# A change to a kernel

A Trainium2 kernel in raw Bass. Each change is traced through the code before it is run; then its result is given, and at the end why.

## The inputs

From the reference program:

~~~python
D_MODEL = 1024
BATCH = 1
SEQ = 128
DEPTH = 2
DEC_BATCH = 1
DEC_SEQ = 256
PAST_LEN = 128
GRID_W = 64
N_EVEN = (DEPTH + 1) // 2
N_ODD = DEPTH // 2
D_A = D_MODEL // 2
D_B = D_MODEL // 2
B_GROUPS = 4
CHUNK = 128
D_EVEN_IN = 3 * D_A + 2 * D_B
D_C = D_MODEL // 4
C_GROUPS = 4
C_GW = D_C // C_GROUPS
N_HEADS = 12
QK_NOPE = 64
QK_ROPE = 32
V_DIM = 64
Q_LORA = 384
KV_LORA = 256
D_ODD_IN = D_C + Q_LORA + KV_LORA + QK_ROPE
ROPE_BASE = 10000.0
Q_BLOCK = 128
N_GROUPS_MOE = 4
EXPERTS_PER_GROUP = 4
N_EXPERTS = N_GROUPS_MOE * EXPERTS_PER_GROUP
TOP_K = 2
D_EXPERT = 256
EPS = 1e-6
MOD_SCALE = 0.5
kernel_name = "hybrid_diffusion_prefix_step"
~~~

The reference program's inputs, by name, type and shape:

~~~text
x_prompt: float32 [1, 128, 1024]
x_sample: float32 [1, 256, 1024]
cache_ckv: float32 [1, 1, 128, 256]
cache_kpe: float32 [1, 1, 128, 32]
c: float32 [1, 1024]
c_ctx: float32 [1024]
mod_w: float32 [2, 1024, 6144]
mod_b: float32 [2, 6144]
norm1_g: float32 [2, 1024]
norm2_g: float32 [2, 1024]
ev_w_in: float32 [1, 1024, 2560]
ev_conv_w: float32 [1, 3, 512]
ev_sgu_norm_g: float32 [1, 512]
ev_sgu_w: float32 [1, 4, 128, 128]
ev_sgu_b: float32 [1, 4, 128]
ev_w_out: float32 [1, 1024, 1024]
od_w_in: float32 [1, 1024, 928]
od_q_norm_g: float32 [1, 384]
od_w_uq: float32 [1, 384, 1152]
od_kv_norm_g: float32 [1, 256]
od_w_ukv: float32 [1, 256, 1536]
od_w_out: float32 [1, 1024, 1024]
moe_wg: float32 [2, 1024, 4]
moe_bg: float32 [2, 4]
moe_we: float32 [2, 1024, 4, 4]
moe_be: float32 [2, 4, 4]
moe_w1: float32 [2, 16, 1024, 256]
moe_w3: float32 [2, 16, 1024, 256]
moe_w2: float32 [2, 16, 256, 1024]
final_norm_g: float32 [1024]
~~~

## The kernel

This version passes the check below. Parts that the changes do not touch are left out, as marked.

~~~python
from contextlib import ExitStack
# ... lines 2 to 7 stand in the diff
P = 128
D = 1024
DC = D // P
TILES = 3
T = TILES * P
# ... lines 13 to 16 left out
QL, KVL, DCF = 384, 256, 256
Z_Q, Z_KV, Z_PE, Z_END = DCF, DCF + QL, DCF + QL + KVL, DCF + QL + KVL + ROPE
# ... lines 19 to 29 stand in the diff
            ev_w_in, ev_conv_w, ev_sgu_norm_g, ev_sgu_w, ev_sgu_b, ev_w_out, od_w_in, od_q_norm_g,
# ... lines 31 to 38 stand in the diff
                sems[name] = ctx.enter_context(nc.semaphore(name))
# ... lines 40 to 50 stand in the diff
        xn = sb("xn", [P, TILES, D])
        yT = sb("yT", [P, DC, T])
        mrow = [sb(f"mrow{l}", [P, 3, 512]) for l in range(2)]
        ga = sb("ga", [P, 2, D])
        cst = sb("cst", [P, C_END])
        condraw = sb("condraw", [P, 2, DC])
        cs32 = sb("cs32", [P, DC, 32])
        modcol = [sb(f"modcol{l}", [P, 3, DC, 2, 2]) for l in range(2)]
        scg = [sb(f"scg{l}", [P, 2, DC, 2]) for l in range(2)]
        gcol = sb("gcol", [P, 2, 2, DC])
        minus_half = sb("minus_half", [P, 1])
        ss = sb("ss", [P, 2 * TILES])
        rstd = sb("rstd", [P, 2 * TILES])
        convw = sb("convw", [P, 3, 4])
        sgug = sb("sgug", [P, 4])
        qg = sb("qg", [P, 3])
# ... lines 67 to 78 stand in the diff
        pr = scratch(1920, 384)
        cv = scratch(2304, 384)
        sguw = scratch(2688, 512).rearrange("p (g n) -> p g n", g=4)
# ... lines 82 to 98 left out
        pinv = scratch(9832, 3, OB)
        ktmp = scratch(9840, 64, OB).rearrange("p (k n) -> p k n", k=4)
        qnT = hT[:, 0:3, :]
# ... lines 102 to 111 stand in the diff
        def probs(t):
            return pr_s[:, (0, P, P + T)[t]:(P, P + T, P + 2 * T)[t]]
# ... lines 114 to 124 stand in the diff
            cursor[0] = s0 + n
# ... lines 126 to 132 stand in the diff
            loads.append((s0, src, shape, waits))
        def mod_items(l, i, limit=NSLOT):
# ... lines 135 to 137 left out
                     (DC, 512), ("mod_mm", 3 * l + i + 1), limit)
        def expert_places(l):
# ... lines 140 to 146 stand in the diff
            s0 = landed[name][0]
            return pool[:, s0 * SLOT:s0 * SLOT + a * b].rearrange("p (a b) -> p a b", a=a)
        mod_items(0, 0)
        for name, at, used in (("v", 2048, ("v_mm", 3)), ("gate_c", 512, ("conv_mm", 4)), ("xa", 1024, ("conv_mm", 4)),
                               ("gate_b", 0, ("conv_mm", 4)), ("u", 1536, ("sgu_mm", 4))):
# ... lines 152 to 157 left out
        places = [expert_places(0)]
# ... lines 159 to 172 left out
        def arrived(eng, name):
            s0, value = landed[name]
            eng.wait_ge(S(f"slot{s0}"), value)
        class Chain:
            def __init__(self, eng, name):
                self.eng, self.sem, self.n, self.turn, self.per = eng, S(name), 0, None, 0
            def link(self, ins):
                self.n += 1
                ins.then_inc(self.sem, 1)
                self.eng.wait_ge(self.sem, self.n if self.turn is None else self.turn * self.per + self.n)
# ... lines 183 to 187 left out
        def norm_columns(l, w):
            i, v = ((0, 0), (1, 1))[w]
# ... lines 190 to 205 stand in the diff
                s, w = 3 * u + k, (moe_w1, moe_w3, moe_w2)[k]
                sp.dma_start(pool[:, s * SLOT:(s + 1) * SLOT],
                             w[l, bass.ds(e, 1)].rearrange("a (p c) n -> p (a c n)", p=P)).then_inc(S(f"slot{s}"), 16)
            def experts(l):
# ... lines 210 to 229 stand in the diff
            for n in range(split, len(loads)):
# ... lines 231 to 233 left out
        def _(gps):
# ... lines 235 to 240 stand in the diff
                gps.wait_ge(S(name + "_ss"), n)
# ... lines 242 to 253 stand in the diff
                root("qc", t + 1, t, QL)
# ... lines 255 to 260 stand in the diff
        def _(act):
            a_ = nc.scalar
            ch = Chain(act, "act_chain")
            def row(src, n):
# ... lines 265 to 272 left out
            for dst, src in early:
                act.dma_start(dst, src).then_inc(S("early"), 16)
# ... lines 275 to 291 left out
            for dst, src in late:
                act.dma_start(dst, src).then_inc(S("late"), 16)
# ... lines 294 to 296 left out
            def squares(name, ready, dst, src, out):
                act.wait_ge(S(ready[0]), ready[1])
                a_.activation(dst, src, ACT.Square, accum_out=out).then_inc(S(name + "_ss"), 1)
# ... lines 300 to 311 left out
            def router_exps(l):
                act.wait_ge(*L(l, "gdiff", 1))
# ... lines 314 to 336 stand in the diff
                    a_.activation(ga[:, n // 2, (n % 2) * 512:(n % 2 + 1) * 512], ps[:, 6 + n % 2, :], ACT.Copy) \
# ... lines 338 to 340 left out
            a_.activation(cs32[:, :, 0:2], condraw[:, :, :].rearrange("p r c -> p c r"), ACT.Silu).then_inc(S("cs32"), 1)
            norm_squares("early", 16 * N_EARLY)
            norm_evacuate(0, 0)
            for t in range(TILES):
# ... lines 345 to 350 stand in the diff
            act.wait_ge(S("sgu_tr"), 1)
            a_.activation(sguT, ps[:, 1, :].rearrange("p (g n) -> p g n", g=4), ACT.Copy).then_inc(S("sguT"), 1)
# ... lines 353 to 358 stand in the diff
            norm_squares("x2", 0)
            norm_evacuate(1, 0)
            for t in range(TILES):
                act.wait_ge(S("z_mm"), 2 * t + 2)
                ch.link(a_.activation(z[:, t, 512:Z_END], ps[:, 2 * t + 1, 0:Z_END - 512], ACT.Copy))
                act.sem_inc(S("z_high"), 1)
# ... lines 365 to 369 left out
            for cc in range(3):
                act.wait_ge(S("qn_tr"), cc + 1)
                a_.activation(qnT[:, cc, :], ps[:, cc, 0:T], ACT.Copy, scale=qg[:, cc:cc + 1]).then_inc(S("qnT"), 1)
# ... lines 373 to 377 left out
            for h in range(NH):
                act.wait_ge(S("k_mm"), h + 1)
                a_.activation(kT[0:NOPE, h % 2, :], ps[0:NOPE, 0, :], ACT.Copy).then_inc(S("kT"), 1)
                act.wait_ge(S("nmax"), h + 1)
                for t in range(TILES):
                    s_ap, p_ap = scores(t), probs(t)
                    ins = a_.activation(p_ap, s_ap, ACT.Exp, bias=nmax[:, t:t + 1], scale=SCALE,
                                        accum_out=psum_of[:, t:t + 1])
                ins.then_inc(S("probs"), 1)
# ... lines 387 to 392 stand in the diff
            gate_rows(1, 1)
            norm_squares("x2", TILES)
# ... lines 395 to 401 left out
        def _(dve):
            v_ = nc.vector
            ch = Chain(dve, "dve_chain")
            link = ch.link
            def mod_round(l, i):
# ... lines 407 to 409 left out
                v_.tensor_tensor(mrow[l][:, i, :], ps[:, 7, :], mrow[l][:, i, :], ALU.add).then_inc(S("mod_row"), 1)
                dve.wait_ge(*L(3 * l + i, "mod_cmm", 1))
                link(v_.tensor_copy(modcol[l][:, i].rearrange("p c v r -> p (c v r)"), ps[:, 6, 0:4 * DC]))
                dve.sem_inc(S("mod_col"), 1)
# ... lines 414 to 418 left out
            def normalise(k):
                for t in range(TILES):
                    dve.wait_ge(*L(k, "norm_root", t + 1))
                    v_.tensor_scalar(xn[:, t, :], x[:, t, :], rstd[:, t:t + 1], None, ALU.mult).then_inc(S("norm_xn"), 1)
# ... lines 423 to 431 left out
            def project_out(l):
                dve.wait_ge(*L(2 * l + 0, "gate_rows", 4))
                for t in range(TILES):
# ... lines 435 to 438 left out
                    v_.tensor_tensor(x[:, t, :], x[:, t, :], xn[:, t, :], ALU.add).then_inc(S("x1"), 1)
            def first_of(dst, values, top):
                b = (P, TILES, 4)
                link(v_.tensor_tensor(R["cand"], values, top.broadcast_to(b), ALU.is_equal))
                link(v_.tensor_tensor(R["cand"], R["cand"], first.broadcast_to(b), ALU.mult))
                link(v_.tensor_reduce(R["cmax"], R["cand"], AX, ALU.max))
                link(v_.tensor_tensor(dst, R["cand"], R["cmax"].broadcast_to(b), ALU.is_equal))
            def router(l):
                b, b44 = (P, TILES, 4), (P, TILES, 4, 4)
                dve.wait_ge(*L(l, "router_mm", 1))
                link(v_.tensor_tensor(R["logits"], ps[:, 6, 0:TILES * 20].rearrange("p (t n) -> p t n", t=TILES),
                                      rb[:, l, :].unsqueeze(1).broadcast_to((P, TILES, 20)), ALU.add))
                glog, elog = R["logits"][:, :, 0:NG], R["logits"][:, :, NG:].rearrange("p t (g e) -> p t g e", g=NG)
                link(v_.tensor_reduce(R["gmax"], glog, AX, ALU.max))
                v_.tensor_tensor(R["gdiff"], glog, R["gmax"].broadcast_to(b), ALU.subtract).then_inc(S("gdiff"), 1)
# ... lines 454 to 460 left out
                v_.tensor_tensor(R["ediff"], R["top2"], R["top1"], ALU.subtract).then_inc(S("ediff"), 1)
                first_of(R["hot2"], R["rest"], R["top2"])
                dve.wait_ge(*L(l, "gexp", 1))
                link(v_.tensor_reduce(R["gsum"], R["gexp"], AX, ALU.add))
                dve.wait_ge(*L(l, "eexp", 1))
# ... lines 466 to 501 stand in the diff
            norm_evacuate(0, 0)
            for t in range(TILES):
                dve.wait_ge(S("v_root"), t + 1)
                v_.tensor_scalar(vn[:, t, :], ps[:, t, :], rstd[:, 3 + t:4 + t], None, ALU.mult).then_inc(S("vn"), 1)
            dve.wait_ge(S("late"), 16 * (N_LATE + 4))
            for j in range(4):
# ... lines 508 to 512 left out
                dve.sem_inc(S("gated"), 1)
# ... lines 514 to 519 left out
                v_.tensor_tensor(yT[:, j, :], cv, ps[:, b2, 0:T], ALU.mult).then_inc(S("y_conv"), 1)
            for g in range(4):
# ... lines 522 to 527 left out
                dve.sem_inc(S("y_sgu"), 1)
            mod_round(0, 1)
            project_out(0)
# ... lines 531 to 537 stand in the diff
            normalise(2)
# ... lines 539 to 542 left out
            for t in range(TILES):
                dve.wait_ge(S("qc_root"), t + 1)
                v_.tensor_scalar(z[:, t, Z_Q:Z_KV], z[:, t, Z_Q:Z_KV], rstd[:, t:t + 1], None, ALU.mult).then_inc(S("qn"), 1)
# ... lines 546 to 548 left out
            def rotate(dst, src, t, tmp):
                shape = tuple(src.shape[:-2]) + (8,)
# ... lines 551 to 570 left out
            dve.sem_inc(S("kpe"), 1)
# ... lines 572 to 602 left out
            dve.sem_inc(S("q_rot"), 1)
            for kt in range(4):
                dve.wait_ge(S("v2_mm"), kt + 1)
                v_.tensor_copy(vv[:, kt, :], bank2((6, 3)[kt % 2], NH * VD)).then_inc(S("vv"), 1)
            def head_probs_out(h):
# ... lines 608 to 612 left out
                v_.tensor_copy(prT, bank2(4, 7 * P)).then_inc(S("pT"), 1)
            def head_out(h):
                dve.wait_ge(S("o_mm"), h + 1)
                v_.tensor_tensor(o[:, :, h * VD:(h + 1) * VD], ps[:, 6 + h % 2, 0:3 * VD].rearrange("p (t n) -> p t n", t=3),
                                 pinv.unsqueeze(2).broadcast_to((P, 3, VD)), ALU.mult).then_inc(S("o_out"), 1)
            dve.wait_ge(S("new_kv"), 32)
            for h in range(NH):
                dve.wait_ge(S("qT_tr"), h + 1)
                v_.tensor_copy(qT[0:QH, h % 2, :], ps[0:QH, 1, 0:T]).then_inc(S("qT"), 1)
# ... lines 622 to 627 left out
                v_.tensor_scalar(nmax, nmax, -SCALE, None, ALU.mult).then_inc(S("nmax"), 1)
# ... lines 629 to 633 left out
            for t in range(TILES):
                dve.wait_ge(S("o_tr"), t + 1)
                v_.tensor_copy(yT[:, 2:DC, t * P:(t + 1) * P], bank2(2 * t, 6 * P).rearrange("p (k n) -> p k n", k=6)) \
                    .then_inc(S("y_att"), 1)
            project_out(1)
# ... lines 639 to 645 stand in the diff
            for t in range(TILES):
                dve.wait_ge(*L(4, "norm_root", t + 1))
                v_.scalar_tensor_tensor(xn[:, t, :], x[:, t, :], rstd[:, t:t + 1], finalg, ALU.mult, ALU.mult) \
                    .then_inc(S("y"), 1)
        @block.tensor
        def _(pe):
            mm, tr = nc.tensor.matmul, nc.tensor.transpose
# ... lines 653 to 673 left out
            def wait_hT(l, w, n=TILES):
                pe.wait_ge(*L(2 * l + w, "norm_hT_act", n))
                pe.wait_ge(*L(2 * l + w, "norm_hT_dve", n))
            def gate_rows(l, k):
                i, v = ((1, 0), (2, 1))[k]
                for n in range(4):
                    r, half = n // 2, n % 2
                    if n >= 2:
                        pe.wait_ge(*L(2 * l + k, "gate_rows", n - 1))
                    at = 64 * v + 32 * half + r
                    mm(ps[:, 6 + n % 2, :], ident[:, at:at + 1].broadcast_to((P, P)), mrow[l][:, i, :], start=True, stop=True) \
                        .then_inc(S("gate_rows_mm"), 1)
            def project_out(l, parts):
                for t in range(TILES):
                    for n in range(2):
                        for k in range(DC):
                            ins = mm(ps[:, 2 * t + n, :], yT[:, k, t * P:(t + 1) * P],
                                     weight(parts[k // 4], 4, D)[:, k % 4, n * 512:n * 512 + 512], start=k == 0, stop=k == DC - 1)
# ... lines 692 to 748 stand in the diff
            wait_hT(0, 0)
# ... lines 750 to 773 left out
            for g in range(4):
                bs, bu = (1, 4)[g % 2], (2, 3)[g % 2]
# ... lines 776 to 793 left out
            pe.wait_ge(*L(0, "gate_rows", 4))
# ... lines 795 to 801 stand in the diff
            mod_round(1, 0)
# ... lines 803 to 831 left out
            for cc in range(2):
                for kt in range(4):
                    src = ckv[:, cc::2] if kt == 1 else z[:, (0, None, 1, 2)[kt], Z_KV + cc:Z_PE:2]
# ... lines 835 to 924 left out
            pe.wait_ge(*L(2, "gate_rows", 4))
# ... lines 926 to 932 stand in the diff
    import numpy as np
    out = np.zeros((P, C_END), np.float64)
    out[:, C_ID:C_ID + P] = np.eye(P)
    p = np.arange(P)
    gw = DCF // 4
    for at, n, tiles in ((C_CS1, P, 1), (C_CS2, 2 * P, 2)):
# ... lines 939 to 949 left out
    for t in range(2):
        tok = t * P + p
        for k, pos in enumerate((tok // GRID_W, tok % GRID_W)):
# ... lines 953 to 959 stand in the diff
       "od_w_uq", "od_kv_norm_g", "od_w_ukv", "od_w_out", "moe_wg", "moe_bg", "moe_we", "moe_be", "moe_w1",
       "moe_w3", "moe_w2", "final_norm_g"]
OUTS = [(1, P, D), (1, 2 * P, D), (1, 1, P, KVL), (1, 1, P, ROPE)]
# ... lines 963 to 974 left out
    for i, shape in enumerate(OUTS):
# ... lines 976 to 979 left out
~~~

## The check

Each version is built for the chip and then run in the instruction-level simulator with its race detector on. The run must end, and the outputs must be finite and agree with the reference within bounds. A version can fail by a data race, a semaphore race, a deadlock, NaN or inf, wrong values, a read of memory that it has not written, or a refusal by the build. The simulator fills memory that was never written with NaN and refuses most reads of bytes that still belong to an earlier tile.

## Change 1, to the kernel above

~~~diff
--- before.py
+++ after.py
@@ -2,6 +2,7 @@
 import concourse.bass as bass
 from concourse import mybir
 F32 = mybir.dt.float32
+I32 = mybir.dt.int32
 ALU = mybir.AluOpType
 ACT = mybir.ActivationFunctionType
 AX = mybir.AxisListType.X
@@ -19,11 +20,16 @@
 NE, NG, EPG, DE = 16, 4, 4, 256
 SLOT = 2048
 NSLOT = 12
-UNROLL = 4
-TURNS = NE // UNROLL
+HALF = P // 2
+PAIRS = NE // 2
+UNROLL = 2
+TURNS = PAIRS // UNROLL
+STEPS = PAIRS + (2 * T - PAIRS) // HALF + 1
+T_CUM, T_ALL, T_ROUNDS, T_END = 0, 8, 9, 17
 SCALE = float(QH) ** -0.5
 NEG = -3.0e38
-C_ID, C_CS1, C_CS2, C_CC, C_COS, C_SIN, C_FIRST, C_END = 0, 128, 384, 1408, 1664, 1696, 1728, 1732
+C_ID, C_CS1, C_CS2, C_CC, C_COS, C_SIN, C_FIRST = 0, 128, 384, 1408, 1664, 1696, 1728
+C_TRI, C_IOTA, C_TOK, C_HALF, C_ONE, C_END = 1732, 1860, 1988, 1991, 2007, 2008
 def cond_of(tile):
     return 0 if tile == 0 else 1
 def program(nc, x_prompt, x_sample, cache_ckv, cache_kpe, c, c_ctx, mod_w, mod_b, norm1_g, norm2_g,
@@ -31,8 +37,8 @@
             od_w_uq, od_kv_norm_g, od_w_ukv, od_w_out, moe_wg, moe_bg, moe_we, moe_be, moe_w1,
             moe_w3, moe_w2, final_norm_g, consts, y_prompt, y_sample, new_ckv, new_kpe):
     with ExitStack() as ctx:
-        def sb(name, shape):
-            return ctx.enter_context(nc.sbuf_tensor(name, shape, F32))
+        def sb(name, shape, dtype=F32):
+            return ctx.enter_context(nc.sbuf_tensor(name, shape, dtype))
         sems = {}
         def S(name):
             if name not in sems:
@@ -40,11 +46,12 @@
             return sems[name]
         TIMES = dict(mod_mm=1, mod_row=1, mod_cmm=1, mod_col=1, norm_root=3, norm_xn=3, norm_tr=3, norm_hT_act=3,
                      norm_hT_dve=3, norm_cols=1, gate_rows=4, gate_rows_mm=4, out_mm=6, x1=3, x2=3, router_mm=1,
-                     gdiff=1, gexp=1, ediff=1, eexp=1, up_mm=48, silu=48, hid=50, hid_tr=48, hidT=50, down_mm=48, acc=50)
+                     gdiff=1, gexp=1, ediff=1, eexp=1, h_tr=3, h_act=3, h_dve=3, mask=1, rank_mm=1, table=1, onehot=1,
+                     meta_mm=1, meta=1, pairs_done=1, y_rows=6 * 16)
         def L(k, name, n):
             return S(name), TIMES[name] * k + n
         RING = NSLOT * SLOT
-        pool = sb("pool", [P, RING + 8192])
+        pool = sb("pool", [P, RING + 8112])
         SCR = RING
         x = sb("x", [P, TILES, D])
         hT = sb("hT", [P, DC, T])
@@ -67,12 +74,16 @@
         wg = sb("wg", [P, 2, DC, NG])
         we = sb("we", [P, 2, DC, NE])
         rb = sb("rb", [P, 2, NG + NE])
-        gates = sb("gates", [P, TILES, NE])
-        rt = sb("rt", [P, 240])
+        idx = sb("idx", [P, STEPS], I32)
+        idx_now = sb("idx_now", [P, 1], I32)
+        slot_of = sb("slot_of", [P, 2 * TILES], I32)
+        table = sb("table", [P, T_END], I32)
+        h_rows = nc.dram_tensor("h_rows", (T, D), F32, kind="Internal").ap()
+        y_rows = nc.dram_tensor("y_rows", (STEPS * P, D), F32, kind="Internal").ap()
         ps = ctx.enter_context(nc.psum_tensor("ps", [P, 8, 512], F32))
         ident = cst[:, C_ID:C_ID + P]
         def scratch(at, n, base=SCR):
-            assert base + at + n <= RING + 8192
+            assert base + at + n <= RING + 8112
             return pool[:, base + at:base + at + n]
         vn = scratch(0, 1536).rearrange("p (t n) -> p t n", t=3)
         gcs = scratch(1536, 384)
@@ -102,10 +113,16 @@
         kvT = hT[:, 3:6, :].rearrange("p a b -> p (a b)")[:, 0:1024].rearrange("p (c n) -> p c n", c=2)
         fmid = [hT[:, :, :].rearrange("p a b -> p (a b)")[:, 2304:3072].rearrange("p (k n) -> p k n", k=2), qT]
         vv = xn[:, :, :].rearrange("p a b -> p (a b)").rearrange("p (t n) -> p t n", t=4)
-        acc = scratch(0, 3072).rearrange("p (t n) -> p t n", t=3)
-        sil = scratch(3072, 512).rearrange("p (b n) -> p b n", b=2)
-        hid = scratch(3584, 512).rearrange("p (b n) -> p b n", b=2)
-        hidT = scratch(4096, 512).rearrange("p (b c n) -> p b c n", b=2, c=2)
+        xg = scratch(0, D)
+        hTe = scratch(D, D)
+        ys = scratch(2 * D, D)
+        sil = scratch(3072, DE)
+        hid = scratch(3328, DE)
+        hidT = scratch(3584, DE).rearrange("p (c n) -> p c n", c=2)
+        zeros = scratch(4608, D)
+        rt = scratch(3840, 1800)
+        gate_in = scratch(5700, STEPS)
+        yg = [yT[:, :, :].rearrange("p a b -> p (a b)"), scratch(0, 3 * D)]
         finalg = scratch(6144, 1024)
         def scores(t):
             return (ps[:, 2, 0:P], ps[:, 2, P:512], ps[:, 3, 0:T])[t]
@@ -114,11 +131,18 @@
         R, at = {}, 0
         for name, n in (("logits", 20), ("gmax", 1), ("gdiff", 4), ("gexp", 4), ("cand", 4), ("cmax", 1), ("ghot", 4),
                         ("esel4", 16), ("esel", 4), ("top1", 1), ("hot1", 4), ("rest", 4), ("top2", 1), ("ediff", 1),
-                        ("hot2", 4), ("eexp", 1), ("gsum", 1), ("den", 1), ("w1", 1), ("w2", 1)):
+                        ("hot2", 4), ("eexp", 1), ("gsum", 1), ("den", 1), ("w1", 1), ("w2", 1), ("weights", 2),
+                        ("hot", 32), ("mask", 16), ("prod", 32), ("rank", 2), ("before", 2), ("half", 2), ("round", 2),
+                        ("step", 2), ("place", 2), ("row", 2), ("steps_hot", 2 * STEPS), ("steps_rhs", 4 * STEPS)):
             R[name] = rt[:, at:at + TILES * n].rearrange("p (t n) -> p t n", t=TILES)
             at += TILES * n
+        assert at + 6 * P <= 1800
+        place_hot = rt[:, at:at + 6 * P].rearrange("p (t k n) -> p t k n", t=TILES, k=2)
         R["esel4"] = R["esel4"].rearrange("p t (g e) -> p t g e", g=NG)
-        first = cst[:, C_FIRST:C_END].unsqueeze(1)
+        hot = R["hot"].rearrange("p t (k n) -> p t k n", k=2)
+        prod = R["prod"].rearrange("p t (k n) -> p t k n", k=2)
+        pairs = scratch(5740, 5 * PAIRS).rearrange("p (m q) -> p m q", m=5)
+        first = cst[:, C_FIRST:C_TRI].unsqueeze(1)
         landed, loads, owner, count, cursor = {}, [], {}, [0] * NSLOT, [0]
         def item(name, n, src, shape, used, limit=NSLOT):
             s0 = cursor[0] if cursor[0] + n <= limit else 0
@@ -126,7 +150,7 @@
             waits = {}
             for s in range(s0, s0 + n):
                 if s in owner:
-                    waits[owner[s][0]] = max(waits.get(owner[s][0], 0), owner[s][1])
+                    waits[owner[s][:-1]] = max(waits.get(owner[s][:-1], 0), owner[s][-1])
                 owner[s] = used
             count[s0] += 1
             landed[name] = (s0, 16 * count[s0])
@@ -140,7 +164,7 @@
             waits, before = [owner.get(s) for s in range(NSLOT)], list(count)
             for s in range(NSLOT):
                 count[s] += TURNS
-                owner[s] = ("down_mm", TILES * NE * (l + 1))
+                owner[s] = ("pair", l, T_CUM + PAIRS - 1 if s < NSLOT // 2 else T_ALL)
             cursor[0] = 0
             return waits, before
         def weight(name, a, b):
@@ -190,16 +214,26 @@
             return (lambda c, r: scg[l][:, w, c, r:r + 1]), (lambda c, r: modcol[l][:, i, c, v, r:r + 1])
         def bank2(b, n):
             return ps[:, b:b + 2, :].rearrange("p b n -> p (b n)")[:, 0:n]
+        def token_half(t, half):
+            return xn[:, t, half * 512:half * 512 + 512]
         N_EARLY, N_LATE = 9, 17
         HT_ACT = 4
-        STEPS = TILES * UNROLL
         block = ctx.enter_context(nc.Block())
         @block.sync
         def _(sp):
+            def steps_until(l, entry):
+                return sp.value_load(table[0:1, entry], min_val=1, max_val=STEPS)
+            def wait_used(key, v):
+                if key[0] == "pair":
+                    sp.wait_ge(*L(key[1], "table", 1))
+                    sp.wait_ge(S(f"L{key[1]}_down_mm"), steps_until(key[1], slice(v, v + 1)))
+                    sp.nop()
+                else:
+                    sp.wait_ge(S(key[0]), v)
             def load(n):
                 s0, src, (a, b), waits = loads[n]
                 for k, v in waits.items():
-                    sp.wait_ge(S(k), v)
+                    wait_used(k, v)
                 sp.dma_start(pool[:, s0 * SLOT:s0 * SLOT + a * b].rearrange("p (a b) -> p a b", a=a), src) \
                     .then_inc(S(f"slot{s0}"), 16)
             def expert_load(l, k, e, u):
@@ -210,20 +244,24 @@
                 waited = {}
                 for s in range(NSLOT):
                     if places[l][0][s]:
-                        k, v = places[l][0][s]
-                        if waited.get(k, 0) < v:
-                            sp.wait_ge(S(k), v)
-                            waited[k] = v
+                        *k, v = places[l][0][s]
+                        if waited.get(tuple(k), 0) < v:
+                            wait_used(k, v)
+                            waited[tuple(k)] = v
                     expert_load(l, s % 3, s // 3, s // 3)
+                sp.wait_ge(*L(l, "table", 1))
                 with sp.Fori(1, TURNS) as i:
                     for u in range(UNROLL):
-                        sp.wait_ge(*L(l, "up_mm", i * STEPS + (TILES * (u + 1) - STEPS)))
+                        steps = steps_until(l, bass.ds(i * UNROLL + (u + 1 - UNROLL), 1))
+                        sp.wait_ge(S(f"L{l}_up_mm"), steps)
                         sp.nop()
-                        expert_load(l, 0, i * UNROLL + u, u)
-                        expert_load(l, 1, i * UNROLL + u, u)
-                        sp.wait_ge(*L(l, "down_mm", i * STEPS + (TILES * (u + 1) - STEPS)))
+                        for e in range(2):
+                            expert_load(l, 0, i * 2 * UNROLL + (2 * u + e), 2 * u + e)
+                            expert_load(l, 1, i * 2 * UNROLL + (2 * u + e), 2 * u + e)
+                        sp.wait_ge(S(f"L{l}_down_mm"), steps)
                         sp.nop()
-                        expert_load(l, 2, i * UNROLL + u, u)
+                        for e in range(2):
+                            expert_load(l, 2, i * 2 * UNROLL + (2 * u + e), 2 * u + e)
             for n in range(split):
                 load(n)
             experts(0)
@@ -235,6 +273,7 @@
             for l in range(2):
                 nc.gpsimd.memset(mrow[l][:, :, :], 0.0).then_inc(S("rows_zero"), 1)
             nc.gpsimd.memset(cs32[:, :, :], 0.0).then_inc(S("cs32_zero"), 1)
+            nc.gpsimd.memset(zeros, 0.0).then_inc(S("zeros"), 1)
             ch = Chain(gps, "gps_chain")
             ch.link(nc.gpsimd.memset(minus_half[:, :], -0.5))
             def root(name, n, at, width):
@@ -242,12 +281,38 @@
                 ch.link(nc.gpsimd.tensor_scalar(rstd[:, at:at + 1], ss[:, at:at + 1], 1.0 / width, EPS, ALU.mult, ALU.add))
                 nc.gpsimd.tensor_tensor(rstd[:, at:at + 1], rstd[:, at:at + 1], minus_half[:, :], ALU.pow) \
                     .then_inc(S(name + "_root"), 1)
+            def tokens_in_out(l):
+                def gather(index):
+                    nc.gpsimd.indirect_dma_start(out=xg, out_offset=None, in_=h_rows[:, :],
+                                                 in_offset=bass.IndirectOffsetOnAxis(ap=index, axis=0)) \
+                        .then_inc(S(f"L{l}_gathered"), 16)
+                gps.wait_ge(*L(l, "meta", 1))
+                gps.wait_ge(S(f"L{l}_stored"), 16)
+                gather(idx[:, 0:1])
+                n = gps.value_load(table[0:1, T_ALL:T_ALL + 1], min_val=PAIRS, max_val=STEPS - 1)
+                with gps.Fori(1, n + 1) as j:
+                    gps.wait_ge(S(f"L{l}_x_tr"), j)
+                    gps.nop()
+                    nc.gpsimd.tensor_copy(idx_now[:, :], idx[:, bass.ds(j, 1)]).then_inc(S(f"L{l}_idx_now"), 1)
+                    gps.wait_ge(*L(l, "meta", 1))
+                    gps.wait_ge(S(f"L{l}_idx_now"), j)
+                    gather(idx_now[:, 0:1])
+                gps.wait_ge(*L(l, "table", 1))
+                gps.wait_ge(S(f"L{l}_stored"), n * 16 + 16)
+                gps.wait_ge(S("rows_written"), 16)
+                for t in range(TILES):
+                    for k in range(2):
+                        nc.gpsimd.indirect_dma_start(out=yg[k][:, t * D:(t + 1) * D], out_offset=None, in_=y_rows[:, :],
+                                                     in_offset=bass.IndirectOffsetOnAxis(
+                                                         ap=slot_of[:, 2 * t + k:2 * t + k + 1], axis=0)) \
+                            .then_inc(S("y_rows"), 16)
             for t in range(TILES):
                 root("norm", t + 1, t, D)
             for t in range(TILES):
                 root("v", t + 1, 3 + t, 512)
             for t in range(TILES):
                 root("norm", TILES + t + 1, t, D)
+            tokens_in_out(0)
             for t in range(TILES):
                 root("norm", 2 * TILES + t + 1, t, D)
             for t in range(TILES):
@@ -255,6 +320,7 @@
                 root("kvc", t + 1, 3 + t, KVL)
             for t in range(TILES):
                 root("norm", 3 * TILES + t + 1, t, D)
+            tokens_in_out(1)
             for t in range(TILES):
                 root("norm", 4 * TILES + t + 1, t, D)
         @block.scalar
@@ -314,23 +380,30 @@
                 a_.activation(R["gexp"], R["gdiff"], ACT.Exp).then_inc(S("gexp"), 1)
                 act.wait_ge(*L(l, "ediff", 1))
                 a_.activation(R["eexp"], R["ediff"], ACT.Exp).then_inc(S("eexp"), 1)
+            def by_tokens(l):
+                for t in range(TILES):
+                    act.wait_ge(*L(l, "h_tr", t + 1))
+                    a_.activation(token_half(t, 0), ps[:, 2 * t, :], ACT.Copy) \
+                        .then_inc(S("h_act"), 1)
+                act.wait_ge(*L(l, "h_act", 3))
+                act.wait_ge(*L(l, "h_dve", 3))
+                act.dma_start(h_rows.rearrange("(t p) d -> p t d", p=P), xn[:, :, :]).then_inc(S(f"L{l}_stored"), 16)
             def experts(l):
-                def silu(n, b):
-                    act.wait_ge(*L(l, "up_mm", n + 1))
-                    a_.activation(sil[:, b, :], ps[:, b, 0:DE], ACT.Silu).then_inc(S("silu"), 1)
-                def hidT_copy(n, b):
-                    act.wait_ge(*L(l, "hid_tr", n + 1))
-                    a_.activation(hidT[:, b], ps[:, 2 + b, 0:DE].rearrange("p (c n) -> p c n", c=2), ACT.Copy) \
-                        .then_inc(S("hidT"), 1)
-                act.wait_ge(*L(l, "eexp", 1))
-                for _ in range(2):
-                    act.sem_inc(S("hidT"), 1)
-                with act.Fori(0, TURNS) as i:
-                    for s in range(STEPS):
-                        silu(i * STEPS + s, s % 2)
-                        if s:
-                            hidT_copy(i * STEPS + s - 1, (s - 1) % 2)
-                    hidT_copy(i * STEPS + STEPS - 1, (STEPS - 1) % 2)
+                def turned_tokens(j):
+                    act.wait_ge(S(f"L{l}_x_tr"), j + 1)
+                    a_.activation(hTe[:, 0:512], ps[:, 2, :], ACT.Copy).then_inc(S(f"L{l}_hTe_act"), 1)
+                turned_tokens(0)
+                n = act.value_load(table[0:1, T_ALL:T_ALL + 1], min_val=PAIRS, max_val=STEPS - 1)
+                with act.Fori(0, n) as j:
+                    act.wait_ge(S(f"L{l}_up_mm"), j + 1)
+                    a_.activation(sil, ps[:, 0, 0:DE], ACT.Silu).then_inc(S(f"L{l}_silu"), 1)
+                    turned_tokens(j + 1)
+                    act.wait_ge(S(f"L{l}_hid_tr"), j + 1)
+                    a_.activation(hidT, ps[:, 1, 0:DE].rearrange("p (c n) -> p c n", c=2), ACT.Copy) \
+                        .then_inc(S(f"L{l}_hidT"), 1)
+                    act.wait_ge(S(f"L{l}_ys"), j + 2)
+                    act.nop()
+                    act.dma_start(y_rows[bass.ds(j * P, P), :], ys).then_inc(S(f"L{l}_stored"), 16)
             def gate_rows(l, k):
                 for n in range(4):
                     act.wait_ge(*L(2 * l + k, "gate_rows_mm", n + 1))
@@ -345,6 +418,10 @@
                 squares("v", ("v_mm", t + 1), vn[:, t, :], ps[:, t, :], ss[:, 3 + t:4 + t])
             for j in range(4):
                 act.wait_ge(S("conv_mm"), j + 1)
+                if j == 0:
+                    act.wait_ge(S("zeros"), 1)
+                    act.dma_start(y_rows[PAIRS * P:, :].rearrange("(s p) d -> p s d", p=P),
+                                  zeros.unsqueeze(1).broadcast_to((P, STEPS - PAIRS, D))).then_inc(S("rows_written"), 16)
                 if j:
                     act.wait_ge(S("gated"), j)
                 a_.activation(gcs, ps[:, (3, 6)[j % 2], 0:T], ACT.Copy).then_inc(S("gate_c"), 1)
@@ -353,6 +430,7 @@
             gate_rows(0, 0)
             norm_squares("x1", 0)
             norm_evacuate(0, 1)
+            by_tokens(0)
             router_exps(0)
             experts(0)
             gate_rows(0, 1)
@@ -387,6 +465,7 @@
             gate_rows(1, 0)
             norm_squares("x1", TILES)
             norm_evacuate(1, 1)
+            by_tokens(1)
             router_exps(1)
             experts(1)
             act.dma_start(finalg, row(final_norm_g, D)).then_inc(S("finalg"), 16)
@@ -466,36 +545,87 @@
                 link(v_.scalar_tensor_tensor(R["den"], R["eexp"], 1.0, R["gsum"], ALU.add, ALU.mult))
                 link(v_.reciprocal(R["w1"], R["den"]))
                 link(v_.tensor_tensor(R["w2"], R["w1"], R["eexp"], ALU.mult))
-                link(v_.tensor_tensor(R["hot1"], R["hot1"], R["w1"].broadcast_to(b), ALU.mult))
-                link(v_.tensor_tensor(R["hot2"], R["hot2"], R["w2"].broadcast_to(b), ALU.mult))
-                link(v_.tensor_tensor(R["hot1"], R["hot1"], R["hot2"], ALU.add))
-                link(v_.tensor_tensor(gates[:, :, :].rearrange("p t (g e) -> p t g e", g=NG),
-                                      R["ghot"].unsqueeze(3).broadcast_to(b44),
-                                      R["hot1"].unsqueeze(2).broadcast_to(b44), ALU.mult))
+                link(v_.tensor_copy(R["weights"][:, :, 0:1], R["w1"]))
+                link(v_.tensor_copy(R["weights"][:, :, 1:2], R["w2"]))
+            def place_tokens(l):
+                b44, b2n = (P, TILES, 4, 4), (P, TILES, 2, NE)
+                for k, name in enumerate(("hot1", "hot2")):
+                    link(v_.tensor_tensor(hot[:, :, k].rearrange("p t (g e) -> p t g e", g=NG),
+                                          R["ghot"].unsqueeze(3).broadcast_to(b44), R[name].unsqueeze(2).broadcast_to(b44), ALU.mult))
+                v_.tensor_tensor(R["mask"], hot[:, :, 0], hot[:, :, 1], ALU.add).then_inc(S("mask"), 1)
+                dve.wait_ge(*L(l, "rank_mm", 1))
+                most, rounds, s1, s2, s3 = (pairs[:, m, :] for m in range(5))
+                link(v_.tensor_reduce(most, ps[:, 7, 48:64].rearrange("p (q e) -> p q e", e=2), AX, ALU.max))
+                link(v_.tensor_scalar(rounds, most, float(HALF), 1.0, ALU.is_gt, ALU.add))
+                for m in range(2, T // HALF):
+                    link(v_.scalar_tensor_tensor(rounds, most, float(m * HALF), rounds, ALU.is_gt, ALU.add))
+                for src, dst, d in ((rounds, s1, 1), (s1, s2, 2), (s2, s3, 4)):
+                    v_.tensor_copy(dst[:, 0:d], src[:, 0:d])
+                    link(v_.tensor_tensor(dst[:, d:], src[:, d:], src[:, 0:PAIRS - d], ALU.add))
+                link(v_.tensor_tensor(s1, s3, rounds, ALU.subtract))
+                v_.tensor_copy(table[:, T_CUM:T_CUM + PAIRS], s1)
+                v_.tensor_copy(table[:, T_ROUNDS:T_END], rounds)
+                v_.tensor_copy(table[:, T_ALL:T_ALL + 1], s3[:, PAIRS - 1:PAIRS]).then_inc(S("table"), 1)
+                for name, of in (("rank", ps[:, 7, 0:48].rearrange("p (t n) -> p t n", t=TILES).unsqueeze(2).broadcast_to(b2n)),
+                                 ("half", cst[:, C_HALF:C_HALF + NE].unsqueeze(1).unsqueeze(1).broadcast_to(b2n))):
+                    link(v_.tensor_tensor(prod, hot, of, ALU.mult))
+                    link(v_.tensor_reduce(R[name], prod, AX, ALU.add))
+                for e in range(2):
+                    link(v_.tensor_tensor(prod.rearrange("p t k (q e) -> p t k q e", e=2)[:, :, :, :, e].rearrange("p t k q -> p (t k) q"),
+                                          hot.rearrange("p t k (q e) -> p t k q e", e=2)[:, :, :, :, e].rearrange("p t k q -> p (t k) q"),
+                                          s1.unsqueeze(1).broadcast_to((P, 2 * TILES, PAIRS)), ALU.mult))
+                link(v_.tensor_reduce(R["before"], prod, AX, ALU.add))
+                link(v_.tensor_scalar(R["round"], R["rank"], float(HALF), None, ALU.is_ge))
+                for m in range(2, T // HALF):
+                    link(v_.scalar_tensor_tensor(R["round"], R["rank"], float(m * HALF), R["round"], ALU.is_ge, ALU.add))
+                link(v_.tensor_tensor(R["step"], R["before"], R["round"], ALU.add))
+                link(v_.scalar_tensor_tensor(R["place"], R["round"], -float(HALF), R["rank"], ALU.mult, ALU.add))
+                link(v_.tensor_tensor(R["place"], R["place"], R["half"], ALU.add))
+                link(v_.scalar_tensor_tensor(R["row"], R["step"], float(P), R["place"], ALU.mult, ALU.add))
+                v_.tensor_copy(slot_of[:, :].rearrange("p (t k) -> p t k", k=2), R["row"])
+                link(v_.tensor_tensor(place_hot, cst[:, C_IOTA:C_IOTA + P].unsqueeze(1).unsqueeze(1).broadcast_to((P, TILES, 2, P)),
+                                      R["place"].unsqueeze(3).broadcast_to((P, TILES, 2, P)), ALU.is_equal))
+                bs = (P, TILES, 2, STEPS)
+                steps_hot = R["steps_hot"].rearrange("p t (k n) -> p t k n", k=2)
+                rhs = R["steps_rhs"].rearrange("p t (v k n) -> p t v k n", v=2, k=2)
+                link(v_.tensor_tensor(steps_hot, cst[:, C_IOTA:C_IOTA + STEPS].unsqueeze(1).unsqueeze(1).broadcast_to(bs),
+                                      R["step"].unsqueeze(3).broadcast_to(bs), ALU.is_equal))
+                link(v_.tensor_tensor(rhs[:, :, 0], steps_hot,
+                                      cst[:, C_TOK:C_TOK + TILES].unsqueeze(2).unsqueeze(3).broadcast_to(bs), ALU.mult))
+                v_.tensor_tensor(rhs[:, :, 1], steps_hot, R["weights"].unsqueeze(3).broadcast_to(bs), ALU.mult) \
+                    .then_inc(S("onehot"), 1)
+                dve.wait_ge(*L(l, "meta_mm", 1))
+                v_.tensor_copy(idx[:, :], ps[:, 6, 0:STEPS])
+                link(v_.tensor_copy(gate_in, ps[:, 6, STEPS:2 * STEPS]))
+                dve.sem_inc(S("meta"), 1)
+            def by_tokens(l):
+                for t in range(TILES):
+                    dve.wait_ge(*L(l, "h_tr", t + 1))
+                    v_.tensor_copy(token_half(t, 1), ps[:, 2 * t + 1, :]) \
+                        .then_inc(S("h_dve"), 1)
             def experts(l):
-                link(v_.memset(acc, 0.0))
-                for _ in range(2):
-                    dve.sem_inc(S("hid"), 1)
-                    dve.sem_inc(S("acc"), 1)
-                def gated_hidden(n, e, t, b):
-                    dve.wait_ge(*L(l, "silu", n + 1))
-                    v_.scalar_tensor_tensor(hid[:, b, :], ps[:, b, DE:2 * DE], gates[:, t, bass.ds(e, 1)], sil[:, b, :],
-                                            ALU.mult, ALU.mult).then_inc(S("hid"), 1)
-                def accumulate(n, t, b):
-                    dve.wait_ge(*L(l, "down_mm", n + 1))
-                    v_.tensor_tensor(acc[:, t, :], bank2(4 + 2 * b, D), acc[:, t, :], ALU.add).then_inc(S("acc"), 1)
-                with dve.Fori(0, TURNS) as i:
-                    for s in range(STEPS):
-                        gated_hidden(i * STEPS + s, i * UNROLL + s // TILES, s % TILES, s % 2)
-                        if s >= 2:
-                            accumulate(i * STEPS + s - 2, (s - 2) % TILES, s % 2)
-                    for s in (STEPS - 2, STEPS - 1):
-                        accumulate(i * STEPS + s, s % TILES, s % 2)
+                def turned_tokens(j):
+                    dve.wait_ge(S(f"L{l}_x_tr"), j + 1)
+                    v_.tensor_copy(hTe[:, 512:D], ps[:, 3, :]).then_inc(S(f"L{l}_hTe_dve"), 1)
+                turned_tokens(0)
+                dve.sem_inc(S(f"L{l}_ys"), 1)
+                n = dve.value_load(table[0:1, T_ALL:T_ALL + 1], min_val=PAIRS, max_val=STEPS - 1)
+                with dve.Fori(0, n) as j:
+                    dve.wait_ge(S(f"L{l}_silu"), j + 1)
+                    v_.scalar_tensor_tensor(hid, ps[:, 0, DE:2 * DE], gate_in[:, bass.ds(j, 1)], sil, ALU.mult, ALU.mult) \
+                        .then_inc(S(f"L{l}_hid"), 1)
+                    turned_tokens(j + 1)
+                    dve.wait_ge(S(f"L{l}_down_mm"), j + 1)
+                    dve.wait_ge(S(f"L{l}_stored"), j * 16 + 16)
+                    v_.tensor_copy(ys, bank2(4, D)).then_inc(S(f"L{l}_ys"), 1)
             def experts_out(l):
                 dve.wait_ge(*L(2 * l + 1, "gate_rows", 4))
-                for t in range(TILES):
-                    link(v_.tensor_tensor(acc[:, t, :], acc[:, t, :], ga[:, cond_of(t), :], ALU.mult))
-                    v_.tensor_tensor(x[:, t, :], x[:, t, :], acc[:, t, :], ALU.add).then_inc(S("x2"), 1)
+                dve.wait_ge(*L(l, "y_rows", 6 * 16))
+                for t in range(TILES):
+                    a, b = (yg[k][:, t * D:(t + 1) * D] for k in range(2))
+                    link(v_.tensor_tensor(a, a, b, ALU.add))
+                    link(v_.tensor_tensor(a, a, ga[:, cond_of(t), :], ALU.mult))
+                    v_.tensor_tensor(x[:, t, :], x[:, t, :], a, ALU.add).then_inc(S("x2"), 1)
             dve.wait_ge(S("early"), 16 * N_EARLY)
             normalise(0)
             mod_round(0, 0)
@@ -531,7 +661,9 @@
             mod_round(0, 2)
             normalise(1)
             norm_evacuate(0, 1)
+            by_tokens(0)
             router(0)
+            place_tokens(0)
             experts(0)
             experts_out(0)
             mod_round(1, 0)
@@ -639,7 +771,9 @@
             mod_round(1, 2)
             normalise(3)
             norm_evacuate(1, 1)
+            by_tokens(1)
             router(1)
+            place_tokens(1)
             experts(1)
             experts_out(1)
             dve.wait_ge(S("finalg"), 16)
@@ -692,57 +826,79 @@
                         ins.then_inc(S("out_mm"), 1)
             def router(l):
                 pe.wait_ge(S("late"), 16 * (N_LATE + 4))
-                wait_hT(l, 1)
                 for t in range(TILES):
                     for at, w, n in ((0, wg, NG), (NG, we, NE)):
                         for cc in range(DC):
                             ins = mm(ps[:, 6, 20 * t + at:20 * t + at + n], hT[:, cc, t * P:(t + 1) * P], w[:, l, cc, :],
                                      start=cc == 0, stop=cc == DC - 1)
                 ins.then_inc(S("router_mm"), 1)
+            def by_tokens(l):
+                for t in range(TILES):
+                    wait_hT(l, 1, t + 1)
+                    for cc in range(DC):
+                        ins = tr(bank2(2 * t, D)[:, cc * P:(cc + 1) * P], hT[:, cc, t * P:(t + 1) * P], ident)
+                    ins.then_inc(S("h_tr"), 1)
+            def place_tokens(l):
+                pe.wait_ge(*L(l, "mask", 1))
+                ones = cst[:, C_ONE:C_ONE + 1].broadcast_to((P, P))
+                for t in range(TILES + 1):
+                    for s in range(min(t + 1, TILES)):
+                        ins = mm(ps[:, 7, NE * t:NE * (t + 1)], cst[:, C_TRI:C_TRI + P] if s == t else ones, R["mask"][:, s, :],
+                                 start=s == 0, stop=s == min(t, TILES - 1))
+                ins.then_inc(S("rank_mm"), 1)
+                pe.wait_ge(*L(l, "onehot", 1))
+                rhs = R["steps_rhs"].rearrange("p t (v k n) -> p t v k n", v=2, k=2)
+                for t in range(TILES):
+                    for k in range(2):
+                        ins = mm(ps[:, 6, 0:2 * STEPS], place_hot[:, t, k, :], rhs[:, t, :, k, :],
+                                 start=(t, k) == (0, 0), stop=(t, k) == (TILES - 1, 1))
+                ins.then_inc(S("meta_mm"), 1)
             def experts(l):
                 before = places[l][1]
-                def arrived_expert(i, s):
-                    pe.wait_ge(S(f"slot{s}"), i * 16 + 16 * (before[s] + 1))
-                def up(i, s):
-                    u, t, b = s // TILES, s % TILES, s % 2
-                    if t == 0:
-                        arrived_expert(i, 3 * u)
-                        arrived_expert(i, 3 * u + 1)
-                    w13 = pool[:, 3 * u * SLOT:(3 * u + 2) * SLOT].rearrange("p (k c n) -> p k c n", k=2, c=DC)
-                    pe.wait_ge(*L(l, "hid", i * STEPS + s + 1))
+                def turn_tokens(j):
+                    pe.wait_ge(S(f"L{l}_gathered"), j * 16 + 16)
                     for cc in range(DC):
-                        ins = mm(ps[:, b, :], hT[:, cc, t * P:(t + 1) * P], w13[:, :, cc, :], start=cc == 0, stop=cc == DC - 1)
-                    ins.then_inc(S("up_mm"), 1)
-                def turn_hidden(i, s):
-                    b = s % 2
-                    pe.wait_ge(*L(l, "hid", i * STEPS + s + 3))
-                    pe.wait_ge(*L(l, "hidT", i * STEPS + s + 1))
+                        ins = tr(bank2(2, D)[:, cc * P:(cc + 1) * P], xg[:, cc * P:(cc + 1) * P], ident)
+                    ins.then_inc(S(f"L{l}_x_tr"), 1)
+                def step(j, u):
+                    w13 = [pool[:, 3 * (2 * u + e) * SLOT:(3 * (2 * u + e) + 2) * SLOT]
+                           .rearrange("p (k c n) -> p k c n", k=2, c=DC) for e in range(2)]
+                    w2 = [pool[:, (3 * (2 * u + e) + 2) * SLOT:3 * (2 * u + e + 1) * SLOT]
+                          .rearrange("p (c n) -> p c n", c=2) for e in range(2)]
+                    halves = [slice(e * HALF, (e + 1) * HALF) for e in range(2)]
+                    pe.wait_ge(S(f"L{l}_hTe_act"), j + 1)
+                    pe.wait_ge(S(f"L{l}_hTe_dve"), j + 1)
+                    for cc in range(DC):
+                        for e, m in enumerate(halves):
+                            ins = mm(ps[m, 0, :], hTe.rearrange("p (c n) -> p c n", c=DC)[:, cc, m], w13[e][:, :, cc, :],
+                                     start=cc == 0, stop=cc == DC - 1)
+                    ins.then_inc(S(f"L{l}_up_mm"), 1)
+                    turn_tokens(j + 1)
+                    pe.wait_ge(S(f"L{l}_hid"), j + 1)
                     for cc in range(2):
-                        ins = tr(ps[:, 2 + b, cc * P:(cc + 1) * P], hid[:, b, cc::2], ident)
-                    ins.then_inc(S("hid_tr"), 1)
-                def down(i, s):
-                    u, t, b = s // TILES, s % TILES, s % 2
-                    if t == 0:
-                        arrived_expert(i, 3 * u + 2)
-                    w2 = pool[:, (3 * u + 2) * SLOT:(3 * u + 3) * SLOT].rearrange("p (c n) -> p c n", c=2)
-                    pe.wait_ge(*L(l, "hidT", i * STEPS + s + 3))
-                    pe.wait_ge(*L(l, "acc", i * STEPS + s + 1))
+                        ins = tr(ps[:, 1, cc * P:(cc + 1) * P], hid[:, cc::2], ident)
+                    ins.then_inc(S(f"L{l}_hid_tr"), 1)
+                    pe.wait_ge(S(f"L{l}_hidT"), j + 1)
+                    pe.wait_ge(S(f"L{l}_ys"), j + 1)
                     for n in range(2):
                         for cc in range(2):
-                            ins = mm(ps[:, 4 + 2 * b + n, :], hidT[:, b, cc, :], w2[:, cc, n * 512:n * 512 + 512],
-                                     start=cc == 0, stop=cc == 1)
-                    ins.then_inc(S("down_mm"), 1)
+                            for e, m in enumerate(halves):
+                                ins = mm(ps[m, 4 + n, :], hidT[:, cc, m], w2[e][:, cc, n * 512:n * 512 + 512],
+                                         start=cc == 0, stop=cc == 1)
+                    ins.then_inc(S(f"L{l}_down_mm"), 1)
+                turn_tokens(0)
                 with pe.Fori(0, TURNS) as i:
-                    for s in range(STEPS):
-                        up(i, s)
-                        if s >= 1:
-                            turn_hidden(i, s - 1)
-                        if s >= 2:
-                            down(i, s - 2)
-                    turn_hidden(i, STEPS - 1)
-                    down(i, STEPS - 2)
-                    down(i, STEPS - 1)
-                pe.wait_ge(*L(l, "acc", TILES * NE + 2))
+                    for u in range(UNROLL):
+                        for s in range(6 * u, 6 * u + 6):
+                            pe.wait_ge(S(f"slot{s}"), i * 16 + 16 * (before[s] + 1))
+                        pe.nop()
+                        so_far = pe.value_load(table[0:1, bass.ds(i * UNROLL + (T_CUM + u), 1)], min_val=0, max_val=STEPS)
+                        rounds = pe.value_load(table[0:1, bass.ds(i * UNROLL + (T_ROUNDS + u), 1)], min_val=1, max_val=T // HALF)
+                        with pe.Fori(0, rounds) as r:
+                            step(so_far + r, u)
+                n = pe.value_load(table[0:1, T_ALL:T_ALL + 1], min_val=PAIRS, max_val=STEPS)
+                pe.wait_ge(S(f"L{l}_ys"), n + 1)
+                pe.nop()
             pe.wait_ge(S("cs32"), 1)
             mod_round(0, 0)
             norm_transposes(0, 0)
@@ -795,7 +951,9 @@
             mod_round(0, 2)
             norm_transposes(0, 1)
             pe.wait_ge(*L(2, "mod_col", 1))
+            by_tokens(0)
             router(0)
+            place_tokens(0)
             experts(0)
             gate_rows(0, 1)
             pe.wait_ge(*L(1, "gate_rows", 4))
@@ -926,7 +1084,9 @@
             mod_round(1, 2)
             norm_transposes(1, 1)
             pe.wait_ge(*L(5, "mod_col", 1))
+            by_tokens(1)
             router(1)
+            place_tokens(1)
             experts(1)
             gate_rows(1, 1)
 def constants():
@@ -953,7 +1113,12 @@
             ang = (pos.astype(np.float32)[:, None] * inv[None, :]).astype(np.float32)
             out[:, C_COS + 16 * t + 8 * k:C_COS + 16 * t + 8 * k + 8] = np.cos(ang)
             out[:, C_SIN + 16 * t + 8 * k:C_SIN + 16 * t + 8 * k + 8] = np.sin(ang)
-    out[:, C_FIRST:C_END] = np.arange(4, 0, -1)
+    out[:, C_FIRST:C_TRI] = np.arange(4, 0, -1)
+    out[:, C_TRI:C_IOTA] = p[:, None] < p[None, :]
+    out[:, C_IOTA:C_TOK] = p
+    out[:, C_TOK:C_HALF] = p[:, None] + P * np.arange(TILES)
+    out[:, C_HALF:C_ONE] = HALF * (np.arange(NE) % 2)
+    out[:, C_ONE] = 1
     return out.astype(np.float32)
 INS = ["x_prompt", "x_sample", "cache_ckv", "cache_kpe", "c", "c_ctx", "mod_w", "mod_b", "norm1_g", "norm2_g",
        "ev_w_in", "ev_conv_w", "ev_sgu_norm_g", "ev_sgu_w", "ev_sgu_b", "ev_w_out", "od_w_in", "od_q_norm_g",
~~~

### Trace

1. Hunks in order.
   - Constants: `HALF`=64, `PAIRS`=8, `UNROLL`=2, `TURNS`=4, `STEPS`=8+760//64+1=20. `cst` grows by 276 columns.
   - `TIMES`: the expert names go to per-layer semaphores. `pool` shrinks from RING+8192 to RING+8112.
   - `gates` and the old `rt` go. `idx`, `idx_now`, `slot_of`, `table`, DRAM `h_rows` and `y_rows` come.
   - Scratch: `xg`, `hTe`, `ys`, `sil`, `hid`, `hidT`, `zeros`, `rt`, `gate_in`, `yg`, `pairs`.
   - SP: waits on register values. Pool: `zeros` memset and `tokens_in_out`. ACT: `by_tokens`, new `experts`, a fill DMA of `y_rows`. DVE: `place_tokens`, `by_tokens`, new `experts`. PE: ranks, metadata, new step loop. `constants` fills the new columns.

2. Space per partition, in floats: +276+20+1+6+17=+320, and −48−240−80=−368. The net is −48. `finalg` ends at 7168, below 8112.

3. Bound on steps. Each round beyond the first of a pair needs at least 64 more assignments, out of 768 in all. The largest sum is 8+11=19, which matches `max_val=STEPS - 1`. The gather for j=n reads `idx[:, 19]`, which exists. Unused places give index 0, a valid row of `h_rows`.

4. Ranks. `C_TRI` as stationary is 1 for s<t, so the product counts earlier tokens, and the block t=3 uses ones for all three tiles. `rounds` is 1+(most>64)+…+(most>320), at most 6. A rank of 383 gives round 5. The three shifted additions make the inclusive sum, and `s3 - rounds` the exclusive one. The arithmetic is right.

5. SP ring. For i=1,u=0 the entry is 2−1=1, the steps before pair 1, so pair 0 is finished, and its slots are 0 to 5. For i=3,u=1 the entry is 6, so pair 5 is finished before pair 7 loads. The owner entries `T_CUM + 7` and `T_ALL` cover pairs 6 and 7. The PE value `i * 16 + 16 * (before[s] + 1)` matches one load per slot per turn.

6. Step loop, j=0. Gather 0 brings gathered to 16, PE turns `xg` and x_tr is 1, ACT and DVE fill `hTe`, up_mm is 1. Silu, then `hid`; PE has turned gather 1 after up 0, and both halves of `hTe` are refilled only after x_tr=2. Down 0 needs ys≥1, given by the initial `sem_inc`. DVE waits stored≥16, the `h_rows` store, then ys is 2. ACT waits `j + 2`=2 and stores. At j=1 DVE waits stored≥32, so store 0 has left `ys`. At j=n−1 gather n exists, because Pool's loop ends at n inclusive. The counts close with no deadlock.

7. `idx_now` reuse: does a gather still read it when Pool overwrites it? x_tr≥j implies gathered≥16·j, so gather j−1 has landed. Closed by `gps.wait_ge(S(f"L{l}_x_tr"), j)`.

8. PSUM. Up and down write partitions 0-63 and 64-127 of one bank with interleaved starts. By the Trainium skill's PSUM page, `first_mm` clears bits per bank and quadrant, so groups in different quadrants do not disturb each other. In bank 0, silu's read and DVE's read are ordered by `silu`, and the next up waits on both `hTe` counts, which follow those reads.

9. `h_rows` and `xn`. The store waits for `h_act` 3 and `h_dve` 3. Later writes of `xn` follow `y_rows`, which follows stored. `yg[1]` covers `xg`, `hTe` and `ys`; Pool waits stored≥16n+16, and the last store follows the last writes there. The norm transposes' banks stand in lines left out, so `h_tr`'s bank reuse rests on unseen lines.

10. `zeros` is `scratch(4608, D)`, so floats 4608 to 5631. `rt` is `scratch(3840, 1800)`, so 3840 to 5639. They overlap from rt offset 768. Which names fall there? The old names sum to 78 and the new to 216, so 294·3=882 floats. `steps_rhs` holds offsets 642 to 881, and `place_hot` 882 to 1649. Both lie over `zeros`.

11. Who reads `zeros`? ACT issues `act.dma_start(y_rows[PAIRS * P:, :]…, zeros…)` at conv j=0, with completion on `rows_written`. Its only waiter is `gps.wait_ge(S("rows_written"), 16)`, after Pool's gather loop. That loop starts only after `meta`, which DVE raises after writing `place_hot`. The name is new, so no left-out line waits on it. Does another wait imply it before DVE's `place_hot`? DVE waits `rank_mm`, `router_mm`, `h_tr` and the exps. Those imply that ACT issued the DMA, not that it completed. So DVE's writes of `steps_rhs` and `place_hot` have no order against the DMA's read. In time the 6 MiB transfer would probably be over, but nothing states it.

12. Second place on the same semaphore: `y_rows` rows from 1024 up. Step j=8 stores `y_rows[bass.ds(j * P, P), :]`, rows 1024 to 1151, which the fill DMA also writes. With about 48 tokens per expert, some pair will likely exceed 64 and n will exceed 8. ACT never waits for `rows_written`. The DMA page of the Trainium skill says two DMAs on one queue are not ordered and only the full completion count orders them. In layer 0 no wait on `rows_written` comes before these stores, so their order rests on other counts.

13. Remaining places. `table` is read by ACT and DVE after `x_tr`, by Pool after `meta`, and by PE after `onehot`; all follow `table`. Final gathers read rows written by stores or the fill, both waited on by Pool. `gate_in` and `pairs` do not overlap `rt` (5700-5719, 5740-5779).

14. Weighing. Routing arithmetic, counts and the per-step handshake close. The missing order between the fill DMA and DVE's `place_hot` holds on every input. Values would probably come out right in time, so the detector is what should object. The forecast is a data race on the `zeros` bytes. The doubt is whether the detector flags accesses far apart in time.

Verdict before the run: it fails with a data race (chance of passing: 33 in 100).

### Result

The version failed with a data race.

~~~text
RaceCondition: Single-core race (core 0)
WRITE(pool) without proper synchronization with prior op READ(pool) that updates rows_written to 16, but this WRITE only waited on rows_written >= 0. The prior op is SDMA packets on HWDGE queue of Activation (qActDynamicHW) engines 0,1,2,3,4,5,6,7,8,9,10,11,12,13,14,15 (#46 on engine 0).
Prior Instruction I-694 : ACT DMACopy wait:S[zeros]>=1 out=[dt.float32@y_rows_set+1048576:[[1024, 128], [131072, 12], [1, 1024]]] in=[dt.float32@pool_set+29184:[[32688, 128], [0, 12], [1, 1024]]] queue=qActDynamicHW mode=Copy oob_is_err=True cce_op=AluOpType.bypass single_packet=False ant_dge_precooked=True  update:S[rows_written]+=16
Current Instruction I-1344 : DVE TensorTensor out=[dt.float32@pool_set+29298:[[32688, 128], [1, 768]]] in=[dt.float32@cst_set+1860:[[2008, 128], [0, 3], [0, 2], [1, 128]], dt.float32@pool_set+28926:[[32688, 128], [1, 6], [0, 128]]] op=AluOpType.is_equal  update:S[dve_chain]++1
~~~

## Trying a fix

Steps 10 and 11 found it: DVE's I-1344 writes `place_hot` from pool+29298 while ACT's I-694 reads `zeros` from pool+29184, with `rows_written` waited only at 0. DVE must wait for 16 before that write; step 12's overlapping `y_rows` stores get the same wait on ACT.

~~~diff
--- before.py
+++ after.py
@@ -394,4 +394,5 @@
                     a_.activation(hTe[:, 0:512], ps[:, 2, :], ACT.Copy).then_inc(S(f"L{l}_hTe_act"), 1)
                 turned_tokens(0)
+                act.wait_ge(S("rows_written"), 16)
                 n = act.value_load(table[0:1, T_ALL:T_ALL + 1], min_val=PAIRS, max_val=STEPS - 1)
                 with act.Fori(0, n) as j:
@@ -584,4 +585,5 @@
                 link(v_.scalar_tensor_tensor(R["row"], R["step"], float(P), R["place"], ALU.mult, ALU.add))
                 v_.tensor_copy(slot_of[:, :].rearrange("p (t k) -> p t k", k=2), R["row"])
+                dve.wait_ge(S("rows_written"), 16)
                 link(v_.tensor_tensor(place_hot, cst[:, C_IOTA:C_IOTA + P].unsqueeze(1).unsqueeze(1).broadcast_to((P, TILES, 2, P)),
                                       R["place"].unsqueeze(3).broadcast_to((P, TILES, 2, P)), ALU.is_equal))
~~~

The DVE wait precedes the writes of `place_hot` and `steps_rhs`, and the ACT wait precedes every `y_rows` store. The fill DMA is issued at conv j=0 and needs neither wait, so no deadlock arises. The semaphore is raised once, so 16 also holds in layer 1, and no space changes. The remaining risk is a second fault that this race hid, in the step loop, the final gathers or left-out scratch users. Chance of passing: 77 in 100.

The patched version failed with a data race.

~~~text
RaceCondition: Single-core race (core 0)
WRITE(table) without proper synchronization with prior op READ(table) which is SP_sequencer instruction #161, but this WRITE is only synchronized with SP_sequencer instructions through #150.
Prior Instruction I-285 :  SP TensorLoad wait:S[table]>=1 out=[R[SP_tmp_load_table_284]] in=[dt.int32@table_set+8:[[17, 1], [1, 1]]] 
Current Instruction I-1877 : DVE TensorCopy out=[dt.int32@table_set+8:[[17, 128], [1, 1]]] in=[dt.float32@pool_set+30355:[[32688, 128], [1, 1]]]  update:S[table]++1
~~~

### A second try, on top of the first

The first fault is gone; one it hid now shows. SP's I-285, behind `table`>=1, reads entry 8, `T_ALL`, of layer 0. DVE's I-1877 copies pool+30355, the last entry of `s3`, over it; the write must be layer 1's. `wait_used` reads the table when slots of pair 7 are reused, which SP may do late, likely before `experts(1)` loads that PE awaits only after the table write. DVE is ordered after SP #150, not #161. The change's single `table`, shared by both layers, set this off. A repair must order SP's last layer-0 read before the write, or separate the bytes. One table per layer separates them for every reader and adds no wait; an SP-to-DVE wait would need unseen load positions.

~~~diff
--- before.py
+++ after.py
@@ -78,5 +78,5 @@
         idx_now = sb("idx_now", [P, 1], I32)
         slot_of = sb("slot_of", [P, 2 * TILES], I32)
-        table = sb("table", [P, T_END], I32)
+        table = [sb(f"table{l}", [P, T_END], I32) for l in range(2)]
         h_rows = nc.dram_tensor("h_rows", (T, D), F32, kind="Internal").ap()
         y_rows = nc.dram_tensor("y_rows", (STEPS * P, D), F32, kind="Internal").ap()
@@ -223,5 +223,5 @@
         def _(sp):
             def steps_until(l, entry):
-                return sp.value_load(table[0:1, entry], min_val=1, max_val=STEPS)
+                return sp.value_load(table[l][0:1, entry], min_val=1, max_val=STEPS)
             def wait_used(key, v):
                 if key[0] == "pair":
@@ -290,5 +290,5 @@
                 gps.wait_ge(S(f"L{l}_stored"), 16)
                 gather(idx[:, 0:1])
-                n = gps.value_load(table[0:1, T_ALL:T_ALL + 1], min_val=PAIRS, max_val=STEPS - 1)
+                n = gps.value_load(table[l][0:1, T_ALL:T_ALL + 1], min_val=PAIRS, max_val=STEPS - 1)
                 with gps.Fori(1, n + 1) as j:
                     gps.wait_ge(S(f"L{l}_x_tr"), j)
@@ -395,5 +395,5 @@
                 turned_tokens(0)
                 act.wait_ge(S("rows_written"), 16)
-                n = act.value_load(table[0:1, T_ALL:T_ALL + 1], min_val=PAIRS, max_val=STEPS - 1)
+                n = act.value_load(table[l][0:1, T_ALL:T_ALL + 1], min_val=PAIRS, max_val=STEPS - 1)
                 with act.Fori(0, n) as j:
                     act.wait_ge(S(f"L{l}_up_mm"), j + 1)
@@ -565,7 +565,7 @@
                     link(v_.tensor_tensor(dst[:, d:], src[:, d:], src[:, 0:PAIRS - d], ALU.add))
                 link(v_.tensor_tensor(s1, s3, rounds, ALU.subtract))
-                v_.tensor_copy(table[:, T_CUM:T_CUM + PAIRS], s1)
-                v_.tensor_copy(table[:, T_ROUNDS:T_END], rounds)
-                v_.tensor_copy(table[:, T_ALL:T_ALL + 1], s3[:, PAIRS - 1:PAIRS]).then_inc(S("table"), 1)
+                v_.tensor_copy(table[l][:, T_CUM:T_CUM + PAIRS], s1)
+                v_.tensor_copy(table[l][:, T_ROUNDS:T_END], rounds)
+                v_.tensor_copy(table[l][:, T_ALL:T_ALL + 1], s3[:, PAIRS - 1:PAIRS]).then_inc(S("table"), 1)
                 for name, of in (("rank", ps[:, 7, 0:48].rearrange("p (t n) -> p t n", t=TILES).unsqueeze(2).broadcast_to(b2n)),
                                  ("half", cst[:, C_HALF:C_HALF + NE].unsqueeze(1).unsqueeze(1).broadcast_to(b2n))):
@@ -612,5 +612,5 @@
                 turned_tokens(0)
                 dve.sem_inc(S(f"L{l}_ys"), 1)
-                n = dve.value_load(table[0:1, T_ALL:T_ALL + 1], min_val=PAIRS, max_val=STEPS - 1)
+                n = dve.value_load(table[l][0:1, T_ALL:T_ALL + 1], min_val=PAIRS, max_val=STEPS - 1)
                 with dve.Fori(0, n) as j:
                     dve.wait_ge(S(f"L{l}_silu"), j + 1)
@@ -895,9 +895,9 @@
                             pe.wait_ge(S(f"slot{s}"), i * 16 + 16 * (before[s] + 1))
                         pe.nop()
-                        so_far = pe.value_load(table[0:1, bass.ds(i * UNROLL + (T_CUM + u), 1)], min_val=0, max_val=STEPS)
-                        rounds = pe.value_load(table[0:1, bass.ds(i * UNROLL + (T_ROUNDS + u), 1)], min_val=1, max_val=T // HALF)
+                        so_far = pe.value_load(table[l][0:1, bass.ds(i * UNROLL + (T_CUM + u), 1)], min_val=0, max_val=STEPS)
+                        rounds = pe.value_load(table[l][0:1, bass.ds(i * UNROLL + (T_ROUNDS + u), 1)], min_val=1, max_val=T // HALF)
                         with pe.Fori(0, rounds) as r:
                             step(so_far + r, u)
-                n = pe.value_load(table[0:1, T_ALL:T_ALL + 1], min_val=PAIRS, max_val=STEPS)
+                n = pe.value_load(table[l][0:1, T_ALL:T_ALL + 1], min_val=PAIRS, max_val=STEPS)
                 pe.wait_ge(S(f"L{l}_ys"), n + 1)
                 pe.nop()
~~~

Each table is now written in one layer only, so no layer-0 read can meet a layer-1 write, on SP or elsewhere. Semaphore counts stay as they were, and both `table` increments come from DVE in order. Space grows by 17 words per partition against a net saving of 48, so it should fit. All printed users are renamed; a left-out user is unlikely, since the name is new. The simulation already reached layer 1's routing, so what remains is layer 1's expert loop and the end. Chance of passing: 80 in 100.

The patched version passed the check.

The run confirms the two patches together: the `rows_written` waits order the fill, and a table per layer separates the bytes; on a chip the patched version was not run. They cure both faults and give up only 17 words per partition. The ACT wait, tested alone by no run, repeats order that DVE's wait already gives through `meta` and `ys`. Where SP's late read stands was guessed from left-out lines.

## Why change 1 failed

The rule for the first race is in the Trainium skill's page on DMA: only the full 16 shows that a DMA is done. That an engine's other waits imply the issue of the DMA is not enough. Before the change there was neither `zeros` nor a fill of `y_rows`, so nothing here needed that order.

The second race is an overwrite before a read is known to be over. A `value_load` is a read of SBUF by a sequencer, and the wait on `table` orders it only after layer 0's write. Layer 1's write needs order after every such read, or other bytes. Before the change SP waited for counts that were constants or came from its loop index, and it read no table, so no such read existed.

On a chip the order is equally missing, but the fill is issued long before. By the code, the reported pair alone would put stray values only in fill rows, and `slot_of` points only at rows of steps that are stored afterwards. Visible damage from this pair is unlikely; not run.

The trace in hindsight. The forecast was right. Step 11 decided it, on the overlap found in step 10; both hold.

In the patched version each store also follows `rows_written` itself: it needs `ys`, which DVE raises after its new wait, and ACT now waits as well. Step 14's doubt, whether accesses far apart in time are flagged, is settled.

Step 13 checked `table` only for write before read, left SP out of the readers, and did not ask about the overwriting in layer 1. The second run found that gap. Step 9 rested partly on left-out lines, step 12 on a guessed load.

To carry over. When scratch views are newly placed over the source or the destination of a DMA, compute the offsets of each view and find, on the engine that overwrites them, a wait for that DMA's full completion count or a chain of waits that leads back to one. A wait on another engine that comes after the overwrite closes nothing. For a buffer that each layer rewrites, list every reader, sequencers that load registers included, and order its last read before the next write, or give each layer its own buffer.
